# A change to a kernel

A Trainium2 kernel in raw Bass. Each change is traced through the code before it is run; then its result is given, and at the end why.

## The inputs

From the reference program:

~~~python
D_MODEL = 1024
BATCH = 1
SEQ = 1024
DEPTH = 1
DEC_BATCH = 8
DEC_SEQ = 4
PAST_LEN = 8192
PAGE_SIZE = 128
DN_HEADS = 6
DN_DK = 64
DN_DV = 64
DN_QK = DN_HEADS * DN_DK
DN_WIDTH = DN_HEADS * DN_DV
CONV_W = 4
ML_HEADS = 6
ML_DK = 64
ML_DV = 64
ML_QK = ML_HEADS * ML_DK
ML_WIDTH = ML_HEADS * ML_DV
S5_WIDTH = D_MODEL - DN_WIDTH - ML_WIDTH
S5_GROUP = 16
S5_GROUPS = S5_WIDTH // S5_GROUP
S5_P = 64
N_MEM = 256
X_HEADS = 4
X_HD = 128
X_WIDTH = X_HEADS * X_HD
D_FF = 4 * D_MODEL
CHUNK = 64
EPS = 1e-6
IN_SIZES = (DN_QK, DN_QK, DN_WIDTH, DN_HEADS, DN_HEADS, DN_WIDTH,
            ML_QK, ML_QK, ML_WIDTH, ML_HEADS, ML_HEADS, ML_WIDTH, S5_WIDTH)
P_IN = 2 * DN_QK + 2 * DN_WIDTH + 2 * DN_HEADS + 2 * ML_QK + 2 * ML_WIDTH + 2 * ML_HEADS + S5_WIDTH
CONV_CH = 2 * DN_QK + DN_WIDTH
kernel_name = 'hybrid_deltanet_mlstm_s5_decoder_step'
~~~

The reference program's inputs, by name, type and shape:

~~~text
x_prompt: float32 [1, 1024, 1024]
x_sample: float32 [8, 4, 1024]
mem_prompt: float32 [1, 256, 1024]
state_dn_conv: float32 [1, 8, 3, 1152]
state_dn_s: float32 [1, 8, 6, 64, 64]
state_ml_c: float32 [1, 8, 6, 64, 64]
state_ml_n: float32 [1, 8, 6, 64]
state_ml_m: float32 [1, 8, 6]
state_ssm_re: float32 [1, 8, 16, 64]
state_ssm_im: float32 [1, 8, 16, 64]
cache_mem_k: float32 [1, 8, 256, 4, 128]
cache_mem_v: float32 [1, 8, 256, 4, 128]
norm_mix: float32 [1, 1024]
w_in: float32 [1, 1024, 3352]
dn_conv_w: float32 [1, 4, 1152]
dn_a_log: float32 [1, 6]
dn_dt_bias: float32 [1, 6]
dn_norm: float32 [1, 64]
ml_i_bias: float32 [1, 6]
ml_f_bias: float32 [1, 6]
ml_norm: float32 [1, 64]
s5_lam_re: float32 [1, 16, 64]
s5_lam_im: float32 [1, 16, 64]
s5_log_dt: float32 [1, 16]
s5_b_re: float32 [1, 16, 64, 16]
s5_b_im: float32 [1, 16, 64, 16]
s5_c_re: float32 [1, 16, 16, 64]
s5_c_im: float32 [1, 16, 16, 64]
s5_d: float32 [1, 16, 16]
s5_w_glu: float32 [1, 256, 256]
s5_b_glu: float32 [1, 256]
w_out: float32 [1, 1024, 1024]
norm_x: float32 [1, 1024]
norm_mem: float32 [1, 1024]
w_xq: float32 [1, 1024, 512]
w_xk: float32 [1, 1024, 512]
w_xv: float32 [1, 1024, 512]
w_xo: float32 [1, 512, 1024]
norm_ff: float32 [1, 1024]
w_ff1: float32 [1, 1024, 4096]
w_ff2: float32 [1, 4096, 1024]
norm_final: float32 [1024]
~~~

## The kernel

This version passes the check below. Parts that the changes do not touch are left out, as marked.

~~~python
from contextlib import ExitStack
import numpy as np
import concourse.bass as bass
from concourse import mybir
F32 = mybir.dt.float32
ALU = mybir.AluOpType
ACT = mybir.ActivationFunctionType
AX = mybir.AxisListType
P = 128
D = 1024
KT = D // P
SEQ, DB, DS = 1024, 8, 4
T = SEQ + DB * DS
NB, BW = 3, T // 3
# ... lines 15 to 22 left out
UNITS, PRODUCTS = 8, 7
CONV = 9
EXT = SEQ + 3 + DB * (DS + 3)
CO = EXT - 3
ST = 8
# ... lines 28 to 58 left out
        self.eng, self.sem, self.n, self.reg, self.per = eng, sem, 0, None, 0
    def value(self):
        return self.n if self.reg is None else self.reg * self.per + self.n
    def __call__(self, ins, wait=True):
# ... lines 63 to 73 left out
def blk(b):
    return slice(b * BW, (b + 1) * BW)
# ... lines 76 to 82 left out
def build(nc, t, o, upto=9):
    ctx = ExitStack()
    with ctx:
# ... lines 86 to 92 left out
        def sem(name):
            if name not in sems:
                sems[name] = nc.alloc_semaphore(name=f"{name}_{stage[0]}")
            return sems[name]
# ... lines 97 to 105 left out
        cst = sb("cst", [P, 3 * 128])
# ... lines 107 to 109 left out
        qkv = feat[:, 14:14 + CONV, :]
        zg = feat[:, 14 + CONV:17 + CONV, :]
        rows = sb("rows", [P, 2, T])
# ... lines 113 to 119 left out
        ps = [ps_two[i // 2][:, (i % 2) * 512:(i % 2 + 1) * 512] for i in range(8)]
        ident, ones, heads = (cst[:, k * 128:(k + 1) * 128] for k in range(3))
        def pcol(name, k=0, n=1):
            return par[:, PC[name] + k:PC[name] + k + n]
        xv = regA[:, :].rearrange("p (k t) -> p k t", k=KT)
        hv = regH[:, :].rearrange("p (k t) -> p k t", k=KT)
        ring = [regW[:, s * KT * P:(s + 1) * KT * P] for s in range(3)]
# ... lines 127 to 132 left out
                return self.reg[:, self.at - cols:self.at]
        A = Carve(regA)
        BL = A(2 * ST * 128).rearrange("p (m n) -> p m n", m=2 * ST)
# ... lines 136 to 142 stand in the diff
        w_glu = more[:, 0:512].rearrange("p (n c) -> p n c", n=2)
        R6 = [zml[0:6, 10, :], qkv[0:6, 2, :], qkv[0:6, 3, :], qkv[0:6, 4, :], zml[0:6, 11, :], qkv[0:6, 5, :]]
        FIRST_SPLIT = 11
# ... lines 146 to 150 left out
        S = Carve(feat[:, 2:11, :].rearrange("p n t -> p (n t)"))
        BT = S(2 * ST * 128).rearrange("p (m n) -> p m n", m=2 * ST)
        Toep = S(16 * 128).rearrange("p (h s n) -> p h s n", h=2, s=ST)
        G = S(2 * ST * CC5).rearrange("p (c s n) -> p c s n", c=2, s=ST)
# ... lines 155 to 175 left out
        def const(name, ap):
            w = ap.shape[1] if len(ap.shape) == 2 else int(np.prod(ap.shape[1:]))
            return t["cst"][:, CC[name]:CC[name] + w]
        def spread(q, tile, name, k, j):
            w = 2 * CW if j < NC // 2 else DB * DS
            for h in range(2):
                src = scr[k, :, j * 2 * CW:j * 2 * CW + w].rearrange("(n h) t -> h n t", h=2)[h]
                q.dma_start(tile[j % 2][64 * h:64 * h + 64, :, 0:w], src.unsqueeze(0).to_broadcast([64, NP, w]))\
# ... lines 184 to 186 left out
        small = sb("small", [P, 16])
        M5 = sb("M5", [P, 3, DB * SB])
        cstate = sb("cstate", [P, CONV, 3 * DB])
# ... lines 190 to 196 stand in the diff
        TILES = [("u", 0), ("u", 1), ("g", 0), ("zg", 0), ("zg", 1), ("zg", 2)]
        for j in range(6):
            TILES += [("c", j), ("l", 9 + j) if j < 3 else ("l", j - 3)]
# ... lines 200 to 203 left out
        fills = [("bt", k) for k in range(4)] + [("u1", k) for k in range(4)] + [("u1s", k) for k in range(2)] + \
                [("u2", k) for k in range(4)] + [("u2s", 0), ("kf", 0), ("kf", 1)] + \
                [("S", r, c) for r in range(3) for c in range(2)] + [("Y", r, h) for r in range(3) for h in range(2)] + \
                [("y1", k) for k in range(4)] + [("y1s", k) for k in range(2)] + [("yo", k) for k in range(4)] + [("yos", 0)] + \
                [("gl", k) for k in range(6)]
# ... lines 209 to 212 left out
            return fills.index(f)
        def emptied(i):
            d = on_dve(fills[i])
# ... lines 216 to 230 stand in the diff
        def norms(n, b, j, b0, b1):
            then(n, b, "LS", j, b0, b1)
            if j != 1:
                then(n, b, "LD", j, b0, b1)
        for b, at_ in enumerate(((9, 1), (9, 2), (10, 0))):
            then(*at_, "HI", b)
            then(10, b, "LO", b)
            if b:
                then(10, b, "LD", 1, 2 * b - 2, b + 1)
# ... lines 240 to 246 stand in the diff
                elif j < 6:
                    norms(n + 1, 2, j, 0, 2)
                    norms(n + 2, 1 if j == 1 else 0, j, 2, 3)
        then(24, 0, "XT")
# ... lines 251 to 256 stand in the diff
                plan += [("B", n, b)] + after.get((n, b), [])
        assert [f for f in plan if f in fills] == fills
        def follow(parts):
# ... lines 260 to 262 left out
        def conv_tile(j):
            return TILES.index(("c", j))
        def power(t, c, k0, k1, n):
            return t[:, c, :, k0:k1].unsqueeze(3).to_broadcast([P, ST, k1 - k0, n])
        def lags(t, c, k):
            return t[:, c, :, :].unsqueeze(2).to_broadcast([P, ST, k, 16])
        def cube(t, k):
            return t[:, 0:ST * k * 16].rearrange("p (s k n) -> p s k n", s=ST, k=k)
        with nc.Block() as block:
# ... lines 272 to 283 stand in the diff
                    sp_.dma_start(ring[n % 3], t["w_in"][n]).then_inc(sem(f"w{n % 3}"), 16)
                    if n == 13:
                        sp_.wait_ge(sem("r_act"), 12)
                        sp_.wait_ge(sem("r_dve"), 6)
                        for q, src in enumerate((rows[0:6, 0, :], rows[32:38, 0, :], rows[64:70, 0, :], rows[96:102, 0, :],
                                                 rows[0:6, 1, :], R6[5])):
                            sp_.dma_start(scr[q], src).then_inc(sem("scr_in"), 16)
                    if n == 14:
                        sp_.wait_ge(sem("hend_ready"), 1 + len(ROUND))
                        sp_.dma_start(w_glu, t["w_glu"].rearrange("n p c -> p n c")).then_inc(sem("glu_w"), 16)
                        sp_.dma_start(o["hend"], hend[:, :, :, :]).then_inc(sem("out_s"), 16)
                sp_.wait_ge(sem("conv_ready"), CONV)
                for name, ap in (("colsel", colsel), ("causal", causal), ("causal4", causal4)):
                    sp_.dma_start(ap, const(name, ap)).then_inc(sem("k_in"), 16)
                sp_.dma_start(mvb[:, :, CW:CNW], const("headsum", headsum).rearrange("p (n m) -> p n m", n=NP)).then_inc(sem("k_in"), 16)
                sp_.wait_ge(sem("silu_ready"), 2 * CONV)
                for name, ap in (("below", below), ("headsum", headsum), ("seqs", seqs)):
                    sp_.dma_start(ap, const(name, ap)).then_inc(sem("k_in"), 16)
                sp_.dma_start(eye, const("eye", eye)).then_inc(sem("eye_in"), 16)
                sp_.wait_ge(sem("gemm"), turn(24, 2) + 1)
                sp_.wait_ge(sem("scr_in"), 6 * 16)
                spread(sp_, bcG, "g", 0, 0)
                spread(sp_, bcB, "b", 1, 0)
                sp_.wait_ge(sem("mend_ready"), 1)
                sp_.dma_start(o["mend"], mend[0:6, :]).then_inc(sem("out_s"), 16)
                sp_.wait_ge(sem("cnew_ready"), CONV)
                sp_.dma_start(o["cnew"], cnew[:, :, :]).then_inc(sem("out_s"), 16)
                sp_.wait_ge(sem("out_s"), 48)
            @block.gpsimd
            def _(pool):
                pool.memset(ext[:, 0:3], 0.0).then_inc(sem("ext_ready"), 1)
# ... lines 315 to 328 stand in the diff
                    lag = 16 * (LC - 1 - i)
                    for h in range(2):
# ... lines 331 to 333 left out
                for n in range(FIRST_SPLIT, NT_IN):
                    i = n - FIRST_SPLIT
                    pool.wait_ge(sem(f"w{n % 3}"), 16 * (n // 3 + 1))
                    if i >= 2:
                        pool.wait_ge(sem("gemm"), 3 * (n - 1))
                    pool.tensor_tensor(win_hi[i % 2], ring[n % 3], ones[:, 0:1].to_broadcast([P, KT * P]), ALU.mult).then_inc(sem("win_hi"), 1)
                    pool.wait_ge(sem("win_hi"), i + 1)
                    pool.tensor_tensor(win_lo[n % 3], ring[n % 3], win_hi[i % 2], ALU.subtract).then_inc(sem("win_lo"), 1)
# ... lines 342 to 365 stand in the diff
                        if i == 0:
                            pe.wait_ge(sem("in_lo"), (b + 1) * KT)
                        for k in range(KT):
                            hi, lo = (w[:, k * P:(k + 1) * P] for w in (win_hi[i % 2], win_lo[n % 3]))
                            pe.matmul(bank[:, 0:BW], hi, in_hi[:, k, blk(b)], start=(k == 0), stop=False)
                            pe.matmul(bank[:, 0:BW], hi, in_lo[:, k, blk(b)], start=False, stop=False)
                            ins = pe.matmul(bank[:, 0:BW], lo, in_hi[:, k, blk(b)], start=False, stop=(k == KT - 1))
# ... lines 373 to 379 stand in the diff
                    ins.then_inc(sem("gemm"), 1)
                def fill(*f):
# ... lines 382 to 384 left out
                    else:
                        pe.wait_ge(sem("root_ready"), NB)
                    return bank_of(i)
                def bt(q):
                    bank = fill("bt", q)
                    pe.wait_ge(sem("bl"), 1)
                    for r in range(4):
                        ins = pe.transpose(bank[:, r * P:(r + 1) * P], BL[:, 4 * q + r, :], ident)
# ... lines 393 to 399 stand in the diff
                    ins.then_inc(sem("fp"), 1)
                def u1s(q):
                    bank = fill("u1s", q)
# ... lines 403 to 406 left out
                def u2(q):
                    bank = fill("u2", q)
                    pe.wait_ge(*emptied(at("u1", 3)))
# ... lines 410 to 413 left out
                def u2s(_):
                    bank = fill("u2s", 0)
                    pe.wait_ge(*emptied(at("u1s", 1)))
# ... lines 417 to 422 left out
                def kf(q):
# ... lines 424 to 433 left out
                def S_(r, c):
                    bank = fill("S", r, c)
                    pe.wait_ge(*emptied(at("u2s", 0)))
# ... lines 437 to 480 left out
                def gl(i):
# ... lines 482 to 488 left out
                def LS_(j, b0, b1):
                    pe.wait_ge(sem("sqr_ready"), j + 1)
                    if j == 0:
                        pe.wait_ge(sem("root_ready"), NB)
                    for b in range(b0, b1):
# ... lines 494 to 496 left out
                        pe.matmul(ps[6 + i % 2][:, 0:BW], heads, ext[:, 3 + b * BW:3 + (b + 1) * BW],
                                  start=True, stop=True).then_inc(sem("l2_ps"), 1)
                follow({"B": B_, "bt": bt, "u1": u1, "u1s": u1s, "u2": u2, "u2s": u2s, "kf": kf, "S": S_, "Y": Y_,
                        "y1": y1, "y1s": y1s, "yo": yo, "yos": yos, "gl": gl, "LS": LS_})
            @block.scalar
            def _(act):
                step = Steps(act, sem("act_step"))
                act.wait_ge(sem("par_in"), 16)
                act.activation(sp[:, DT, :], pcol("ldt", 0, ST), ACT.Exp).then_inc(sem("trig"), 1)
                act.wait_ge(sem("angle"), 1)
                act.activation(sp[:, MAG, :], sp[:, LRD, :], ACT.Exp).then_inc(sem("trig"), 1)
                act.activation(sp[:, MAG8, :], sp[:, LRD, :], ACT.Exp, scale=float(LC)).then_inc(sem("trig"), 1)
                act.wait_ge(sem("angle"), 2)
# ... lines 510 to 536 stand in the diff
                        act.wait_ge(sem("r_dve"), 4)
                    if (kind, j, b) == ("l", 11, 0):
                        act.wait_ge(sem("r_act"), 12)
                        act.wait_ge(sem("mend_ready"), 1)
                    if kind != "c":
                        if kind == "l" and j < 9 and b == 0:
                            act.wait_ge(*emptied(at("yos", 0)))
                        dst = {"u": u, "zg": zg, "l": zml, "g": rows[:, 1:2, :]}[kind][:, j, blk(b)]
                        act.activation(dst, bank[:, 0:BW], ACT.Silu if kind == "zg" else ACT.Sigmoid if kind == "l" and j >= 9 else ACT.Copy)\
                           .then_inc(sem("evac"), 1)
# ... lines 547 to 551 left out
                    if b < 2:
                        act.activation(ext[:, 3 + b * BW:3 + (b + 1) * BW], ps[b][:, 0:BW], ACT.Copy).then_inc(sem("evac"), 1)
                    else:
                        act.activation(ext[:, 3 + 2 * BW:3 + SEQ], ps[b][:, 0:PB2], ACT.Copy).then_inc(sem("ext_ready"), 1)
                        act.activation(by_seq(ext[:, SEQ + 3:EXT], 7)[:, :, 3:7], by_seq(ps[b][:, PB2:BW]), ACT.Copy)\
                           .then_inc(sem("evac"), 1)
                def SI_(j):
# ... lines 559 to 567 left out
                    act.activation(qkv[:, j, 0:SEQ], acc[:, 0:SEQ], ACT.Silu).then_inc(sem("silu_ready"), 1)
                    act.activation(by_seq(qkv[:, j, SEQ:T]), by_seq(acc[:, SEQ + 3:SEQ + 3 + DB * 7], 7)[:, :, 0:DS],
                                   ACT.Silu).then_inc(sem("silu_ready"), 1)
                    if j < 6:
                        act.wait_ge(sem("silu_ready"), j * 2 + 2)
                        act.activation(ext[:, 3:3 + T], qkv[:, j, :], ACT.Square).then_inc(sem("sqr_ready"), 1)
# ... lines 574 to 583 left out
                def bt(q):
                    act.activation(BT[:, 4 * q:4 * q + 4, :], filled("bt", q)[:, :].rearrange("p (m n) -> p m n", m=4), ACT.Copy)\
                       .then_inc(sem("fa"), 1)
                def u1(q):
                    act.activation(U1[:, :, 2 * q:2 * q + 2, :].rearrange("p g i n -> p i g n"),
                                   filled("u1", q)[:, :].rearrange("p (i g n) -> p i g n", i=2, g=16), ACT.Copy).then_inc(sem("fa"), 1)
                def u1s(q):
                    act.activation(Us[:, :, 6 - 2 * q:8 - 2 * q, :].rearrange("p g i n -> p i g n"),
                                   filled("u1s", q)[0:8, :].rearrange("p (i g n) -> p i g n", i=2, g=16), ACT.Copy).then_inc(sem("fa"), 1)
                def u2(q):
                    act.activation(U2[:, 4 * q:4 * q + 4, 8:136], filled("u2", q)[:, :].rearrange("p (m n) -> p m n", m=4), ACT.Copy)\
                       .then_inc(sem("fa"), 1)
                def u2s(_):
# ... lines 597 to 599 left out
                def kf(q):
# ... lines 601 to 616 left out
                def GE_(_):
# ... lines 618 to 620 left out
                def gl(i):
                    act.activation(sig[i], filled("gl", i)[:, 0:BW], ACT.Sigmoid, bias=pcol("glu", i // NB)).then_inc(sem("fa"), 1)
                def XT_():
                    act.activation(small[:, 1:2], pcol("eps"), ACT.Exp).then_inc(sem("table"), 1)
                raw, bias, one = rows[:, 1, :], pcol("bias"), pcol("one")[0:6]
                w1, w2, w3, w4, w5 = R6[1:6]
                enext = R6[5]
                def R_(k):
                    if k == 0:
                        act.activation(small[0:6, 2:3], pcol("alog")[0:6], ACT.Exp).then_inc(sem("r_act"), 1)
                        step(act.activation(w1, raw[32:38, :], ACT.Abs, bias=bias[32:38]))
                        step(act.activation(w1, w1, ACT.Exp, scale=-1.0))
                        act.activation(w1, w1, ACT.Ln, bias=one).then_inc(sem("r_act"), 1)
                        act.activation(w2, raw[32:38, :], ACT.Relu, bias=bias[32:38]).then_inc(sem("r_act"), 1)
                        act.activation(w3, raw[64:70, :], ACT.Identity, bias=bias[64:70]).then_inc(sem("r_act"), 1)
                    if k == 2:
                        act.wait_ge(sem("r_dve"), 1)
                        act.activation(w1, raw[96:102, :], ACT.Identity, bias=bias[96:102]).then_inc(sem("r_act"), 1)
                        step(act.activation(w2, raw[96:102, :], ACT.Abs, bias=bias[96:102]))
                        step(act.activation(w2, w2, ACT.Exp, scale=-1.0))
                        act.activation(w2, w2, ACT.Ln, bias=one).then_inc(sem("r_act"), 1)
                        act.activation(rows[32:38, 0, :], raw[0:6, :], ACT.Sigmoid).then_inc(sem("r_act"), 1)
                        act.activation(rows[64:70, 0, :], rows[0:6, 0, :], ACT.Exp).then_inc(sem("r_act"), 1)
                    if k == 5:
                        act.wait_ge(sem("r_dve"), 3)
                        act.activation(rows[32:38, 1, :], w5, ACT.Exp).then_inc(sem("r_act"), 1)
# ... lines 647 to 650 left out
                        act.activation(rows[0:6, 1, :], w2, ACT.Exp).then_inc(sem("r_act"), 1)
                        act.wait_ge(sem("r_dve"), 6)
                        act.activation(rows[96:102, 1, :], w3, ACT.Exp).then_inc(sem("r_act"), 1)
# ... lines 654 to 656 left out
            def _(dve):
                step = Steps(dve, sem("dve_step"))
# ... lines 659 to 677 left out
                step(dve.tensor_tensor(Lp[:, 0, :, 1:2], S(MAG).unsqueeze(2), S(COS).unsqueeze(2), ALU.mult), wait=False)
                step(dve.tensor_tensor(Lp[:, 1, :, 1:2], S(MAG).unsqueeze(2), S(SIN).unsqueeze(2), ALU.mult), wait=False)
                tt2(S(X3), lr, lr, ALU.mult)
                tt2(S(X4), li, li, ALU.mult)
                step(dve.tensor_scalar(S(X1).unsqueeze(2), Lp[:, 0, :, 1:2], 1.0, None, ALU.subtract), wait=False)
                step(dve.tensor_copy(S(X2).unsqueeze(2), Lp[:, 1, :, 1:2]), wait=False)
# ... lines 684 to 702 left out
                def grow(t, last, q):
                    z = 1
                    while z < last:
                        zr, zi = (t[:, c, :, z:z + 1].to_broadcast([P, ST, z]) for c in range(2))
                        f = [x[:, 0:ST * z].rearrange("p (s l) -> p s l", s=ST) for x in q]
# ... lines 708 to 713 left out
                for k in range(3):
                    out = (F[:, 0, :, 1], F[:, 1, :, 1]) if k == 2 else b
                    step(product(out[0], out[1], a[0], a[1], a[0], a[1], [x[:, 0:ST] for x in quarter], 1))
# ... lines 717 to 738 stand in the diff
                    step(dve.tensor_tensor(q0, ar, br, ALU.mult), wait=False)
                    step(dve.tensor_tensor(q1, ai, bi, ALU.mult))
                    step(dve.tensor_tensor(out(0), q0, q1, ALU.subtract))
# ... lines 742 to 746 left out
                c16 = [S(k).unsqueeze(2).to_broadcast([P, ST, 16]) for k in (CR, CI)]
                f16 = [x[:, 0:ST * 16].rearrange("p (s n) -> p s n", s=ST) for x in quarter]
                step(product(Bb[:, 0], Bb[:, 1], braw[:, 0], braw[:, 1], c16[0], c16[1], f16, 1))
                blv = BL.rearrange("p (s c) n -> p c s n", c=2)
                six(lambda c: blv[:, c].rearrange("p s (k n) -> p s k n", k=LC), power(Lp, 0, 0, LC, 16), power(Lp, 1, 0, LC, 16),
                    lags(Bb, 0, LC), lags(Bb, 1, LC), LC, 1).then_inc(sem("bl"), 1)
                dve.wait_ge(sem("bl"), 1)
                six(lambda c: CL[:, c], power(Lp, 0, 0, LP, 16), power(Lp, 1, 0, LP, 16),
                    lags(craw, 0, LP), lags(craw, 1, LP), LP, -1).then_inc(sem("cl"), 1)
# ... lines 756 to 766 left out
                dve.wait_ge(*emptied(at("u2s", 0)))
# ... lines 768 to 771 left out
                def S_(r, c):
# ... lines 773 to 790 left out
                    dve.wait_ge(sem("dve_step"), step.n)
# ... lines 792 to 799 left out
                    dve.wait_ge(sem("dve_step"), step.n)
                    dve.wait_ge(sem("xs"), 2 + r)
                    for k in range(2):
                        ins = dve.tensor_copy(hend[:, k, s0:s1, 0:1], X[:, k, s0:s1, DB + CC5:DB + CC5 + 1])
                    ins.then_inc(sem("hend_ready"), 1)
# ... lines 805 to 811 stand in the diff
                    sample = by_seq(ext[:, SEQ + 3:EXT], 7)
                    step(dve.tensor_copy(sample[:, :, 0:3], by_seq(cstate[:, j, :], 3)))
                    step(dve.tensor_copy(cnew[:, j, 0:3], ext[:, SEQ:SEQ + 3]), wait=False)
# ... lines 815 to 822 left out
                def LO_(b):
                    dve.wait_ge(sem("gemm"), 3 * FIRST_SPLIT - 2 + b)
                    dve.wait_ge(sem("in_hi"), (b + 1) * KT)
                    for k in range(KT):
                        dve.tensor_tensor(in_lo[:, k, blk(b)], hv[:, k, blk(b)], in_hi[:, k, blk(b)], ALU.subtract).then_inc(sem("in_lo"), 1)
# ... lines 828 to 849 left out
                def GM_(_):
                    dve.wait_ge(*emptied(at("gl", 5)))
                    for n in range(2):
                        v = u[:, n, :]
                        dve.tensor_tensor(v, v, qkv[:, 6 + n, :], ALU.mult).then_inc(sem("glu_done"), 1)
                w1, w2, w3, w4, w5 = R6[1:6]
# ... lines 856 to 864 left out
                def R_(k):
                    if k == 1:
# ... lines 867 to 872 left out
                        step(dve.tensor_tensor_scan(g[:, 0:SEQ], chunk0, w1[:, 0:SEQ], 0.0, ALU.mult, ALU.add), wait=False)
                        step(dve.tensor_tensor_scan(g[:, SEQ:T], resets[0:6, :], w1[:, SEQ:T], 0.0, ALU.mult, ALU.add))
                        dve.sem_inc(sem("r_dve"), 1)
                    if k == 3:
# ... lines 877 to 881 left out
                        step(dve.tensor_tensor_scan(w2[:, 0:SEQ], chunk0, w1[:, 0:SEQ], 0.0, ALU.mult, ALU.add), wait=False)
# ... lines 883 to 888 left out
                    if k == 4:
                        dve.wait_ge(sem("r_act"), 7)
                        dve.memset(rows[:, 1, :], 0.0).then_inc(sem("r_dve"), 1)
# ... lines 892 to 894 left out
                        step(dve.scalar_tensor_tensor(w3, w3, -2.0794415416798357, w2, ALU.add, ALU.subtract), wait=False)
                        step(dve.tensor_tensor(w1, w2, w4, ALU.subtract))
                        step(dve.tensor_copy(rows[64:70, 1, :], w3), wait=False)
                        step(dve.tensor_copy(rows[96:102, 0, :], w1), wait=False)
                        before = by_chunk(w4)[:, 0:NC - 1, CW - 1:CW]
                        step(dve.tensor_copy(w2[:, 0:CW], w1[:, 0:CW]), wait=False)
                        step(dve.tensor_tensor(by_chunk(w2)[:, 1:NC, :], by_chunk(w1)[:, 1:NC, :],
                                               before.to_broadcast([6, NC - 1, CW]), ALU.add), wait=False)
# ... lines 903 to 905 left out
                        step(dve.tensor_tensor(by_chunk(w3), by_chunk(w3), chunk_end(w1), ALU.add), wait=False)
                        dve.tensor_tensor(by_seq(w3[:, SEQ:T]), by_seq(w3[:, SEQ:T]), seq_end(w1), ALU.add).then_inc(sem("r_dve"), 1)
                        step(dve.tensor_copy(mend[0:6, 0:1], w4[:, SEQ - 1:SEQ]))
                        dve.tensor_copy(mend[0:6, 1:1 + DB].unsqueeze(2), m5[2][:, :, DS:DS + 1]).then_inc(sem("mend_ready"), 1)
# ... lines 910 to 934 left out
        R, vn, Sd, kw, eL, sT = (mats(1)[0] for _ in range(6))
# ... lines 936 to 956 left out
        def full(bank, w=CW):
            return bank[:, 0:NP * w].rearrange("p (n m) -> p n m", n=NP)
        def third(bank, k, w=CW):
# ... lines 960 to 998 left out
        with nc.Block() as block:
            @block.sync
            def _(q):
# ... lines 1002 to 1041 left out
            def _(pool):
                pool.wait_ge(sem("eye_in"), 16)
                def D_(c):
# ... lines 1045 to 1048 left out
                    pool.tensor_tensor(kbt[c % 6][:, :, 0:W(c)], qkv[:, 3:6, tokens(c)], bc(bcB, c), ALU.mult).then_inc(sem("kb"), 1)
                def R_(c):
# ... lines 1051 to 1055 left out
                    pool.tensor_tensor(qe[c % 2], qkv[:, 0:3, tokens(c)], bc(bcE, c), ALU.mult).then_inc(sem("kq"), 1)
# ... lines 1057 to 1071 left out
                pool.tensor_tensor(S8, S8, last_of(bcE).unsqueeze(3).to_broadcast([P, DB, NP, CW]), ALU.mult).then_inc(sem("s_decay"), 1)
            @block.tensor
            def _(pe):
# ... lines 1075 to 1131 left out
                def K_(c):
# ... lines 1133 to 1135 left out
                    turned(ps[4], qkv[:, 6:9, tokens(c)], W(c)).then_inc(sem("tok"), 1)
# ... lines 1137 to 1144 left out
                def V_(c):
                    pe.wait_ge(sem(f"pd{c % 2}"), ev(c, L))
                    pe.wait_ge(sem("r"), c + 1)
                    triple(ps[6], U[c % 4], R).then_inc(sem("Vp"), 1)
# ... lines 1149 to 1244 left out
                triple(ps[1], U[0], R).then_inc(sem("Vp"), 1)
# ... lines 1246 to 1257 left out
            def _(act):
# ... lines 1259 to 1269 left out
                def T_piece(c):
                    if c >= 4:
                        act.wait_ge(sem("Vp"), c - 3)
                    act.activation(U[c % 4], eye.unsqueeze(1).to_broadcast([P, NP, CW]), ACT.Copy).then_inc(sem("ueye"), 1)
# ... lines 1274 to 1276 left out
                def O_(c):
                    act.wait_ge(sem("dSp"), c + 1)
                    act.activation(qkv[:, 0:3, tokens(c)], third(ps[7], 0), ACT.Copy).then_inc(sem("oo"), 1)
# ... lines 1280 to 1307 left out
            def _(dve):
# ... lines 1309 to 1360 left out
                def R_(c):
                    dve.wait_ge(sem("Rp"), c + 1)
                    dve.wait_ge(sem("kv"), c + 1)
                    dve.tensor_tensor(R, vb[c % 4], full(ps[6]), ALU.subtract).then_inc(sem("r"), 1)
# ... lines 1365 to 1411 left out
                dve.tensor_tensor(R, vb[0], full(ps[0]), ALU.subtract).then_inc(sem("r"), 1)
                dve.wait_ge(sem("nd"), c + 1)
                last = bc(bcW, c)[:, :, DS - 1::DS].rearrange("p n b -> p b n")
                dve.tensor_tensor(CN8, CN8, last.unsqueeze(3).to_broadcast([P, DB, NP, CNW]), ALU.mult).then_inc(sem("c_decay"), 1)
# ... lines 1416 to 1450 left out
        squares = [qkv[:, 3 + k, :] for k in range(6)]
# ... lines 1452 to 1487 left out
        o_hi = [tile_at(25), place["rows"] + 4 * T, tile_at(10), spot]
# ... lines 1489 to 1497 left out
        NG = UNITS * PRODUCTS
# ... lines 1499 to 1519 left out
        def summed(u_, p, q):
            if p == 2:
                return (sem("w_sum"), 8 * (u_ - 1) + 6 + q + 1) if u_ else (sem("w_sum0"), q + 1)
            return sem("w_sum"), 8 * u_ + 2 * (p - 4) + q + 1
# ... lines 1524 to 1567 left out
        with nc.Block() as block:
            @block.sync
            def _(q):
# ... lines 1571 to 1579 left out
                def x_block(b):
                    q.dma_start(xv[:, :, blk(b)], t["xT"][:, :, blk(b)]).then_inc(sem(f"xr{b}"), 16)
# ... lines 1582 to 1594 left out
                for b in range(DB):
                    q.dma_start(kc[b], t["ck"][:, b, :]).then_inc(sem(f"kc{b}"), 16)
                    if b % 2 and b > 1:
                        n = b // 2 - 1
                        q.dma_start(qkv[:, 3 + n, 0:1024], t["w_xo2"][n]).then_inc(sem(f"wx{n}"), 16)
                q.dma_start(qkv[:, 6, 0:1024], t["w_xo2"][3]).then_inc(sem("wx3"), 16)
# ... lines 1601 to 1607 left out
                for u_ in range(1, UNITS):
                    for k, p in ((0, 0), (1, 0), (6, 5), (7, 5), (4, 4), (5, 4), (2, 6), (3, 6)):
                        q.wait_ge(*low_done(2 * ((u_ - 1) * PRODUCTS + p) + k % 2))
                        if k // 2 in (0, 2):
                            q.wait_ge(*summed(u_ - 1, 4 if k < 2 else 6, k % 2))
                        q.dma_start(RAW[k], t["w_ff"][u_, k]).then_inc(sem(f"rw{k}"), 16)
                for n, (cols, tiles) in enumerate(((slice(0, HALF), 0), (slice(HALF, HALF + TQ), KT), (slice(HALF + TQ, T), 2 * KT))):
                    for k in range(0, KT, 2):
                        q.wait_ge(sem("f_h"), tiles + k + 2)
                        q.dma_start(o["yT"][:, k:k + 2, cols], xv[:, k:k + 2, cols]).then_inc(sem("y_out"), 16)
# ... lines 1618 to 1620 left out
            def _(pool):
                def halves(i, hi, lo, raw):
                    pool.tensor_tensor(hi, raw, ones[:, 0:1].to_broadcast([P, KT * P]), ALU.mult).then_inc(sem("wo_hi"), 1)
# ... lines 1624 to 1654 left out
            def _(pe):
# ... lines 1656 to 1658 left out
                for j in range(6):
                    if j == 3:
                        pe.wait_ge(sem("m_sum"), KT - 1)
                        pe.matmul(ps[7][:, 0:NMEM], ones, msq[0], start=True, stop=True).then_inc(sem("m_ps"), 1)
# ... lines 1663 to 1700 left out
                def gemm(i, w, kt, rhs):
# ... lines 1702 to 1711 left out
                def norm(r, b):
                    pe.wait_ge(sem("n_sum"), (r * NB + b + 1) * KT)
                    pe.matmul(ps[norm_bank(r, b)][:, 0:BW], ones, nsum, start=True, stop=True).then_inc(sem("n_ps"), 1)
# ... lines 1715 to 1883 left out
            def _(act):
                def mixed_square(j):
                    act.activation(squares[j], mixed[j], ACT.Square).then_inc(sem("mix_sq"), 1)
# ... lines 1887 to 1899 left out
                act.activation(root[:, 0:NMEM], ps[7][:, 0:NMEM], ACT.Sqrt, bias=pcol("eps"), scale=1.0 / D).then_inc(sem("m_root"), 1)
# ... lines 1901 to 1908 left out
                def x_high(b, k):
                    act.wait_ge(sem("n_h"), b * KT + k + 1)
                    act.activation(mixed_hi[k][:, blk(b)], hv[:, k, blk(b)], ACT.Copy).then_inc(sem("x_hi"), 1)
# ... lines 1912 to 1923 left out
                def square(r, b, n):
# ... lines 1925 to 1928 left out
                    act.activation(nsq[i % 2], xv[:, n, blk(b)], ACT.Square).then_inc(sem("n_sq"), 1)
                def norm_root(r, b):
# ... lines 1931 to 1933 left out
                    act.activation(root, ps[norm_bank(r, b)][:, 0:BW], ACT.Sqrt, bias=pcol("eps"), scale=1.0 / D).then_inc(sem("n_root"), 1)
                def evac_q(b, n):
                    act.wait_ge(sem("gg"), Q0 + b * XH + n + 1)
                    act.activation(qT[:, n, blk(b)], ps[(Q0 + b * XH + n) % 3][:, 0:BW], ACT.Copy).then_inc(sem("ge"), 1)
# ... lines 1938 to 1993 left out
                def high(b, k):
                    act.wait_ge(sem("n_h"), (NB + b) * KT + k + 1)
                    act.activation(V_HI[k // 4][:, k % 4, EARLY[b]], hv[:, k, EARLY[b]], ACT.Copy).then_inc(sem("h_hi"), 1)
# ... lines 1997 to 2078 left out
                for n in range(NG - 1):
                    p, after, ahead = n % PRODUCTS, n and read_by_act(n - 1), n + 2 < NG
# ... lines 2081 to 2136 left out
            def _(dve):
# ... lines 2138 to 2543 left out
def lay_out(x):
# ... lines 2545 to 2567 left out
    qkv = np.concatenate([part["q"], part["k"], part["v"]], 1)
# ... lines 2569 to 2572 left out
    a["w_in"] = tiles(np.concatenate(cols, 1), P)
# ... lines 2574 to 2585 left out
    def put(name, v, rows=slice(0, P)):
# ... lines 2587 to 2638 left out
    ins = {k: nc.dram_tensor(f"{k}_in", v.shape, F32, kind="ExternalInput").ap() for k, v in arrays.items()}
# ... lines 2640 to 2663 left out
~~~

## The check

Each version is built for the chip and then run in the instruction-level simulator with its race detector on. The run must end, and the outputs must be finite and agree with the reference within bounds. A version can fail by a data race, a semaphore race, a deadlock, NaN or inf, wrong values, a read of memory that it has not written, or a refusal by the build. The simulator fills memory that was never written with NaN and refuses most reads of bytes that still belong to an earlier tile. The race detector takes semaphore waits and drains, with what follows from them, as order. Queue order serves between TensorE's matmuls and transposes, except in the row-tile case below; on another engine it does not order a compute instruction's write after an earlier compute instruction's read, whatever the distance. It also counts as data races, when nothing orders them, two engines on one PSUM bank and 32-partition quadrant, reads included; two matmuls from different row tiles of one tiling mode into one bank and quadrant; and two Pool instructions in which different Q7 cores both read or both write the same 16 partitions, the cores being counted from each operand's start partition. A wait on an engine's compute instruction covers its earlier compute instructions. Most reads of SBUF or PSUM bytes last written under another tensor's name are refused, padding included.

## Change 1, to the kernel above

~~~diff
--- before.py
+++ after.py
@@ -136,7 +136,8 @@
         tA, tB = A(ST * LP * 16), A(ST * LP * 16)
         CL = A(2 * ST * LP * 16).rearrange("p (c s k o) -> p c s k o", c=2, s=ST, k=LP)
         decay = A(ST * CC5).rearrange("p (s c) -> p s c", s=ST)
-        braw, craw, Bb = (A(2 * ST * 16).rearrange("p (c s n) -> p c s n", c=2, s=ST) for _ in range(3))
+        Bb = A(2 * ST * 16).rearrange("p (c s n) -> p c s n", c=2, s=ST)
+        braw, craw = (rows[:, 0, k * 256:(k + 1) * 256].rearrange("p (c s n) -> p c s n", c=2, s=ST) for k in range(2))
         U1 = regA[:, 0:2048].rearrange("p (g i n) -> p g i n", g=16, i=LC)
         Ysb = regA[:, 0:16 * 136].rearrange("p (g n) -> p g n", g=16)
         sig = [qkv[:, 6 + k // NB, blk(k % NB)] for k in range(6)]
@@ -190,7 +191,7 @@
         cnew = sb("cnew", [P, CONV, 3 + 3 * DB])
         mend = sb("mend", [P, 1 + DB])
         DT, LRD, TH, MAG, SIN, COS, KR, CR, CI, X1, X2, X3, X4, INV, MAG8, Z1, Z2 = range(17)
-        for n in ("par_in cst_in x0 x1 x2 sq_sum table sq_ready ss_ps root_ready h_ready w0 w1 w2 gemm evac dve_step act_step "
+        for n in ("par_in cst_in x0 x1 x2 w_gain raw_evac sq_sum table sq_ready ss_ps root_ready h_ready w0 w1 w2 gemm evac dve_step act_step "
                   "bc_in h0_in us_zero toep_zero toep_in angle trig bl cl tables fp fa fv xs ext_ready conv_ready "
                   "win_hi win_lo in_hi in_lo silu_ready glu_w gelu glu_done sqr_ready l2_ps l2_root l2_done rows_in r_act r_dve mend_ready cnew_ready hend_ready out_s scr_in").split():
             sem(n)
@@ -216,15 +217,14 @@
             return sem("fv" if d else "fa"), sum(on_dve(f) == d for f in fills[:i + 1])
         def bank_of(i):
             return ps[3 + i % 3]
-        after = {(2, 0): [("bt", 0), ("bt", 1)], (2, 1): [("bt", 2), ("bt", 3)], (2, 2): [("u1", 0), ("u1", 1)],
-                 (3, 0): [("u1", 2), ("u1", 3), ("R", 0)], (3, 1): [("u1s", 0), ("u1s", 1)], (3, 2): [("u2", 0), ("u2", 1)],
-                 (4, 0): [("u2", 2), ("u2", 3), ("R", 1)], (4, 1): [("u2s", 0), ("kf", 0)], (4, 2): [("kf", 1)],
-                 (5, 0): [("S", 0, 0), ("S", 0, 1), ("R", 2)], (5, 1): [("S", 1, 0), ("S", 1, 1)], (5, 2): [("S", 2, 0), ("S", 2, 1)],
-                 (6, 0): [("R", 3)],
+        after = {(3, 0): [("R", 0)], (3, 1): [("bt", 0), ("bt", 1)], (3, 2): [("bt", 2), ("bt", 3), ("u1", 0)],
+                 (4, 0): [("u1", 1), ("u1", 2), ("u1", 3), ("R", 1)], (4, 1): [("u1s", 0), ("u1s", 1), ("u2", 0)], (4, 2): [("u2", 1), ("u2", 2), ("u2", 3)],
+                 (5, 0): [("u2s", 0), ("kf", 0), ("kf", 1), ("R", 2)], (5, 1): [("S", 0, 0), ("S", 0, 1)], (5, 2): [("S", 1, 0), ("S", 1, 1)],
+                 (6, 0): [("S", 2, 0), ("S", 2, 1), ("R", 3)],
                  (7, 0): [("Y", 0, 0), ("Y", 0, 1), ("R", 4)], (7, 1): [("Y", 1, 0), ("Y", 1, 1)], (7, 2): [("Y", 2, 0), ("Y", 2, 1)],
                  (8, 0): [("y1", 0), ("y1", 1)], (8, 1): [("y1", 2), ("y1", 3)], (8, 2): [("y1s", 0), ("y1s", 1)],
                  (9, 0): [("yo", 0), ("yo", 1), ("R", 5)], (9, 1): [("yo", 2)], (9, 2): [("yo", 3), ("yos", 0)],
-                 (11, 2): [("GE", 0)], (13, 0): [("gl", 0), ("gl", 1)], (14, 0): [("gl", 2), ("gl", 3)],
+                 (13, 0): [("gl", 0), ("gl", 1)], (14, 0): [("gl", 2), ("gl", 3)],
                  (15, 0): [("gl", 4), ("gl", 5)], (15, 1): [("GM", 0)]}
         def then(n, b, *piece):
             after.setdefault((n, b), []).append(piece)
@@ -240,7 +240,9 @@
         for n, (kind, j) in enumerate(TILES):
             if kind == "c":
                 then(n, 2, "CV", j)
-                then(n + 1, 0, "SI", j)
+                then(n + 1, 2 if j == 2 else 0, "SI", j)
+                if j == 2:
+                    then(n + 1, 2, "GE", 0)
                 if j == 2:
                     norms(n + 2, 0, j, 0, 2)
                     norms(n + 2, 1, j, 2, 3)
@@ -251,6 +253,8 @@
         OPENING = [(0, 0), (1, 0), (0, 1), (1, 1), (0, 2), (1, 2)]
         def turn(n, b):
             return OPENING.index((n, b)) if n < 2 else n * NB + b
+        def evacuated(i):
+            return (sem("raw_evac"), i + 1) if i < 6 else (sem("evac"), i - 5)
         plan = [("B", n, b) for n, b in OPENING]
         for n in range(2, NT_IN):
             for b in range(NB):
@@ -272,12 +276,14 @@
             @block.sync
             def _(sp_):
                 sp_.dma_start(par[:, :], t["par"]).then_inc(sem("par_in"), 16)
-                for b in range(NB):
+                def x_block(b):
                     sp_.dma_start(xv[:, :, blk(b)], t["xT"][:, :, blk(b)]).then_inc(sem(f"x{b}"), 16)
-                    if b == 0:
-                        sp_.dma_start(cst[:, :], t["cst"][:, 0:384]).then_inc(sem("cst_in"), 16)
-                    if b < 2:
-                        sp_.dma_start(ring[b], t["w_in"][b]).then_inc(sem(f"w{b}"), 16)
+                sp_.dma_start(ring[0], t["w_in"][0]).then_inc(sem("w0"), 16)
+                x_block(0)
+                sp_.dma_start(cst[:, :], t["cst"][:, 0:384]).then_inc(sem("cst_in"), 16)
+                sp_.dma_start(ring[1], t["w_in"][1]).then_inc(sem("w1"), 16)
+                x_block(1)
+                x_block(2)
                 for n in range(2, NT_IN):
                     if n >= 3:
                         sp_.wait_ge(sem("gemm"), turn(n - 3, 2) + 1)
@@ -315,14 +321,20 @@
                 pool.memset(Us[:, :, 0:4, :], 0.0).then_inc(sem("us_zero"), 1)
                 pool.memset(Us[:, :, 8:12, :], 0.0).then_inc(sem("us_zero"), 1)
                 pool.memset(Toep, 0.0).then_inc(sem("toep_zero"), 1)
+                def with_gain(n):
+                    w = ring[n].rearrange("p (k m) -> p k m", k=KT)
+                    pool.wait_ge(sem(f"w{n}"), 16)
+                    pool.tensor_tensor(w, w, pcol("mix", 0, KT).unsqueeze(2).to_broadcast([P, KT, P]), ALU.mult).then_inc(sem("w_gain"), 1)
+                pool.wait_ge(sem("par_in"), 16)
+                with_gain(0)
                 pool.dma_start(R6[0][:, 0:SEQ], t["cmask"]).then_inc(sem("rows_in"), 16)
                 pool.dma_start(above, t["cst"][:, CC["above"]:CC["above"] + 6 * CW].rearrange("p (l m) -> p l m", l=6)).then_inc(sem("h0_in"), 16)
                 pool.dma_start(h0[:, :, :, :], t["h0"]).then_inc(sem("h0_in"), 16)
                 pool.dma_start(resets[:, :], t["resets"]).then_inc(sem("h0_in"), 16)
                 pool.dma_start(cstate[:, :, :], t["cstate"]).then_inc(sem("h0_in"), 16)
-                pool.wait_ge(sem("h_ready"), NB * KT)
                 pool.dma_start(braw, t["s5_b"]).then_inc(sem("bc_in"), 16)
                 pool.dma_start(craw, t["s5_c"]).then_inc(sem("bc_in"), 16)
+                with_gain(1)
                 pool.wait_ge(sem("toep_zero"), 1)
                 pool.wait_ge(*emptied(at("kf", 1)))
                 for i in range(LC):
@@ -342,24 +354,27 @@
             @block.tensor
             def _(pe):
                 pe.wait_ge(sem("par_in"), 16)
-                for k in range(12):
+                for k in range(17):
                     pe.matmul(ps[7][0:120, 0:120], par[:, 0:120], par[:, 0:120], start=True, stop=True)
-                pe.wait_ge(sem("cst_in"), 16)
-                for k in range(KT):
-                    pe.wait_ge(sem("sq_ready"), k + 1)
-                    ins = pe.matmul(ps[5][:, 0:BW], ones, hv[:, k, blk(0)], start=(k == 0), stop=(k == KT - 1))
-                ins.then_inc(sem("ss_ps"), 1)
                 def summed(b):
-                    pe.wait_ge(sem("sq_sum"), 7 * b)
+                    pe.wait_ge(sem("cst_in"), 16)
+                    pe.wait_ge(sem("sq_sum"), 7 * (b + 1))
                     pe.matmul(ps[5 + b][:, 0:BW], ones, qkv[:, 2, blk(b)], start=True, stop=True).then_inc(sem("ss_ps"), 1)
                 def B_(n, b):
-                    if (n, b) in ((1, 0), (1, 1)):
-                        summed(b + 1)
                     if b == 0:
                         pe.wait_ge(sem(f"w{n % 3}"), 16 * (n // 3 + 1))
                     bank = ps[turn(n, b) % 3]
                     if turn(n, b) >= 3:
-                        pe.wait_ge(sem("evac"), turn(n, b) - 2)
+                        pe.wait_ge(*evacuated(turn(n, b) - 3))
+                    if n < 2:
+                        pe.wait_ge(sem("w_gain"), n + 1)
+                        pe.wait_ge(sem(f"x{b}"), 16)
+                        for k in range(KT):
+                            if n == 1 and k == 4:
+                                summed(b)
+                            ins = pe.matmul(bank[:, 0:BW], ring[n][:, k * P:(k + 1) * P], xv[:, k, blk(b)], start=(k == 0), stop=(k == KT - 1))
+                        ins.then_inc(sem("gemm"), 1)
+                        return
                     if n >= FIRST_SPLIT:
                         i = n - FIRST_SPLIT
                         pe.wait_ge(sem("win_lo"), i + 1)
@@ -373,7 +388,7 @@
                         ins.then_inc(sem("gemm"), 1)
                         return
                     for k in range(KT):
-                        if n == 0:
+                        if n == 2:
                             pe.wait_ge(sem("h_ready"), b * KT + k + 1)
                         ins = pe.matmul(bank[:, 0:BW], ring[n % 3][:, k * P:(k + 1) * P], hv[:, k, blk(b)],
                                         start=(k == 0), stop=(k == KT - 1))
@@ -393,7 +408,7 @@
                     ins.then_inc(sem("fp"), 1)
                 def u1(q):
                     bank = fill("u1", q)
-                    pe.wait_ge(sem("evac"), 2 * NB)
+                    pe.wait_ge(sem("raw_evac"), 2 * NB)
                     for r in range(4):
                         i, half = 2 * q + r // 2, r % 2
                         ins = pe.transpose(bank[:, r * P:(r + 1) * P], u[:, half, LC - 1 - i:SEQ:LC], ident)
@@ -510,27 +525,29 @@
                 act.activation(sp[:, SIN, :], sp[:, SIN, :], ACT.Sin).then_inc(sem("trig"), 1)
                 act.activation(sp[:, COS, :], sp[:, COS, :], ACT.Sin).then_inc(sem("trig"), 1)
                 act.activation(small[:, 1:2], pcol("eps"), ACT.Sqrt).then_inc(sem("table"), 1)
-                def squares(b):
+                def squares(b, k0=0, k1=KT):
                     act.wait_ge(sem(f"x{b}"), 16)
-                    for k in range(KT):
+                    for k in range(k0, k1):
                         act.activation(hv[:, k, blk(b)], xv[:, k, blk(b)], ACT.Square).then_inc(sem("sq_ready"), 1)
                 def in_root(b):
                     act.wait_ge(sem("ss_ps"), b + 1)
                     act.activation(qkv[:, 1, blk(b)], ps[5 + b][:, 0:BW], ACT.Sqrt, bias=pcol("eps"), scale=1.0 / D)\
                        .then_inc(sem("root_ready"), 1)
                 squares(0)
+                squares(1, 0, 4)
                 in_root(0)
-                squares(1)
+                squares(1, 4)
                 squares(2)
                 in_root(1)
+                in_root(2)
                 def HI_(b):
                     act.wait_ge(sem("fp"), at("y1s", 1) + 1)
                     for k in range(KT):
                         act.activation(in_hi[:, k, blk(b)], hv[:, k, blk(b)], ACT.Copy).then_inc(sem("in_hi"), 1)
                 def B_(n, b):
                     kind, j = TILES[n]
-                    if (n, b) == (1, 1):
-                        in_root(2)
+                    if n < 2:
+                        return
                     act.wait_ge(sem("gemm"), turn(n, b) + 1)
                     bank = ps[turn(n, b) % 3]
                     if (kind, j, b) == ("l", 10, 0):
@@ -717,22 +734,42 @@
                     a, b = b, a
                 step(dve.memset(F[:, 0, :, 0:1], 1.0), wait=False)
                 step(dve.memset(F[:, 1, :, 0:1], 0.0))
-                def add_in(b, k):
+                def square_sum(b):
                     total = qkv[:, 2, blk(b)]
-                    i = (b - 1) * 7 + k
-                    dve.wait_ge(sem("sq_ready"), b * KT + k + 1)
-                    if k > 1:
-                        dve.wait_ge(sem("sq_sum"), i - 1)
-                    dve.tensor_tensor(total, hv[:, 0, blk(b)] if k == 1 else total, hv[:, k, blk(b)], ALU.add).then_inc(sem("sq_sum"), 1)
-                for b in range(NB):
+                    for k in range(1, KT):
+                        i = b * 7 + k
+                        dve.wait_ge(sem("sq_ready"), b * KT + k + 1)
+                        if k > 1:
+                            dve.wait_ge(sem("sq_sum"), i - 1)
+                        dve.tensor_tensor(total, hv[:, 0, blk(b)] if k == 1 else total, hv[:, k, blk(b)], ALU.add).then_inc(sem("sq_sum"), 1)
+                def inverse_root(b):
                     dve.wait_ge(sem("root_ready"), b + 1)
                     step(dve.reciprocal(qkv[:, 0, blk(b)], qkv[:, 1, blk(b)]))
-                    for k in range(KT):
+                def raw_evac(n, b):
+                    dve.wait_ge(sem("gemm"), turn(n, b) + 1)
+                    dve.tensor_tensor(u[:, n, blk(b)], ps[turn(n, b) % 3][:, 0:BW], qkv[:, 0, blk(b)], ALU.mult).then_inc(sem("raw_evac"), 1)
+                def normed(b, k0, k1):
+                    for k in range(k0, k1):
                         dve.scalar_tensor_tensor(hv[:, k, blk(b)], xv[:, k, blk(b)], pcol("mix", k), qkv[:, 0, blk(b)],
                                                  ALU.mult, ALU.mult).then_inc(sem("h_ready"), 1)
-                        if b < 2 and k:
-                            add_in(b + 1, k)
+                square_sum(0)
+                inverse_root(0)
+                raw_evac(0, 0)
+                raw_evac(1, 0)
+                square_sum(1)
+                normed(0, 0, 4)
+                inverse_root(1)
+                raw_evac(0, 1)
+                raw_evac(1, 1)
+                square_sum(2)
+                normed(0, 4, KT)
+                inverse_root(2)
+                raw_evac(0, 2)
+                raw_evac(1, 2)
+                normed(1, 0, KT)
+                normed(2, 0, KT)
                 dve.wait_ge(sem("h_ready"), NB * KT)
+                dve.wait_ge(sem("gemm"), 2 * NB)
                 dve.wait_ge(sem("bc_in"), 32)
                 def six(out, ar, ai, br, bi, k, n):
                     q0, q1 = cube(tA, k), cube(tB, k)
@@ -805,7 +842,7 @@
                 def CV_(j):
                     w = [par[:, PC["conv"]:PC["conv"] + CONV * 4].rearrange("p (j t) -> p j t", t=4)[:, j, k:k + 1]
                          for k in range(4)]
-                    dve.wait_ge(sem("evac"), conv_tile(j) * 3 + 3)
+                    dve.wait_ge(*evacuated(conv_tile(j) * 3 + 2))
                     dve.wait_ge(sem("ext_ready"), j + 2)
                     if j:
                         dve.wait_ge(sem("silu_ready"), j * 2)
~~~

### Trace

1. Diff in order.
- `braw, craw` leave the `regA` carve for `rows[:, 0, 0:256]` and `[256:512]`; `Bb` stays in `regA`.
- New semaphores `w_gain`, `raw_evac`.
- `after`: fills (banks 3 to 5) move later. `("R",0)` stays in slot (3,0) but now precedes every fill. `GE` leaves the table.
- `SI` of conv tile 2 moves from (11,0) to (11,2), with `GE` behind it.
- `evacuated(i)`: `raw_evac` for turns 0..5, `evac` from turn 6.
- SP: opening DMAs reordered.
- Pool: `with_gain(0/1)` scales `ring[0]`, `ring[1]` in place; the `h_ready` wait goes.
- PE: 17 warm-up matmuls on `ps[7]`; sums through `summed(b)` into `ps[5+b]`; tiles 0 and 1 multiply `xv`; `h_ready` waits move to n == 2; `u1` waits on `raw_evac`.
- ACT: squares split, roots moved, evacuation of n < 2 dropped.
- DVE: `square_sum`, `inverse_root`, `raw_evac`, `normed`; new wait `gemm >= 6`; `CV` wait re-based.

2. Sizes. ST*16*2 = 8*16*2 = 256, and two of these take columns 0..511 of a 1056-column row. The rearrange gives [P,2,8,16], the old shape. `regA` use shrinks.

3. Does anything touch `rows[:,0]` between the DMA and the DVE reads? The "g" tile goes to `rows[:, 1:2, :]`. ACT `R_(0)` writes w1..w3 and `small` only. The first writers of row 0 are in DVE's `R_(1)` and ACT's `R_(2)`. DVE reads both tiles after `dve.wait_ge(sem("bc_in"), 32)`. The reads of `craw` are the q0 and q1 products in `six`; `step(...)` on q1 waits, and that wait covers q0. `R_(2)` waits `r_dve >= 1`. The tensor name is `rows` throughout, so the ownership rule is kept.

4. Algebra. Before: sum of w * (x * mix * inv). After: (w * mix) @ x, then times `qkv[:, 0, blk(b)]`, which is per token and equal on all partitions because `ones` spreads the sum. `mix` is [P, KT], broadcast over m in `p (k m)`, matching `pcol("mix", k)` in `normed`. The value is unchanged up to rounding.

5. Ring hazards. Pool waits `w0 >= 16`, multiplies in place, incs `w_gain` to 1; PE waits `w_gain >= n + 1`. Reloading ring[0] at n = 3 waits `gemm >= turn(0,2)+1 = 5`; n = 4 waits 6. Both follow PE's `w_gain` waits, so neither the gain write nor Pool's wait on `w0`/`w1` can meet the second load. Pool operands are in SBUF only, in place on the same partitions.

6. Opening by hand. Turn 0 (0,0) in ps0. Turn 1 (1,0) in ps1, and at k == 4 `summed(0)` waits `sq_sum >= 7`, writes ps5, `ss_ps` = 1. ACT has run squares(0) and half of squares(1), then `in_root(0)`. DVE: `inverse_root(0)`, `raw_evac(0,0)` on gemm 1, `raw_evac(1,0)` on gemm 2. Turn 2 in ps2. Turn 3 in ps0 waits `raw_evac >= 1`; at k == 4 `summed(1)` waits `sq_sum >= 14`, supplied by `square_sum(1)`, which needs sq_ready 16 from ACT after `in_root(0)`. Turn 4 waits 2, turn 5 waits 3. `raw_evac(0,1)` needs root_ready 2, from ss_ps 2 inside turn 3. `summed(2)` in turn 5 waits 21; `square_sum(2)` runs after `raw_evac(1,1)`, gemm 4. No cycle. The raw_evac order 00,10,01,11,02,12 equals turns 0..5.

7. Does the interleaved sum spoil an open accumulation? It goes to ps5, ps6 or ps7 while the open group is in ps0..2. The Trainium skill's PSUM page says a `first_mm` clears bits only in its own bank and written quadrants. Closed.

8. Counts after the opening. Turn 6 waits `evacuated(3)` = raw_evac 4; turn 9 waits `evacuated(6)` = evac 1, the first ACT evacuation. `CV` for tile 6: `evacuated(20)` = evac 15; turns 6..20 are 15 evacuations. `gemm` still rises once per turn, so its constants hold. `h_ready` rises b-major: block 0 k 0..3, then 4..7, then blocks 1 and 2, matching `b * KT + k + 1`.

9. DVE writes over its own reads. `normed(0,0,4)` overwrites squares read by `square_sum(0)`; `inverse_root(0)` ends in a `step` wait that covers them. The same holds for blocks 1 and 2. In `square_sum`, i - 1 = b*7 + k - 1 is exactly the previous add's count.

10. `regA` reuse: BL, tA, tB and Bb cover `xv`. Readers are PE turns 0..5 (`gemm >= 6`), ACT squares (`sq_ready` 24 in `square_sum(2)`) and DVE's normed (`h_ready >= 24`). All closed.

11. Fill banks. The first fills sit in ps3..5 and `fill` waits `root_ready >= NB`, so ACT's read of ps5 is over. `u1` waits `raw_evac >= 6` before reading `u`. DVE stands on `emptied(at("u2s", 0))` before its pieces; ACT reaches u2s at (5,0) without needing DVE's `R_(1)`. Then ACT's `R_(2)` waits r_dve 1, which DVE can supply. No cycle in the printed lines.

12. `("R",0)` on ACT used to follow u1 fills, hence `bl`; now it follows B(3,0). It writes qkv[0:6, 2..4, :]. The squared-sum use of qkv 2 is ordered by `in_root` waiting `ss_ps` 3. Whether a DVE scratch such as `quarter` lies in qkv 3 or 4 is in lines left out. Its read of `rows[:,1]` follows the (2,2) evacuation with the (3,0) evacuation and one small Exp between. No printed wait names that read, and the distance is shorter than before. This remains an open risk.

13. SI of tile 2 at (11,2): its Square still precedes the norms at (12,0), and DVE's CV 3 at (12,2) still waits `silu_ready` 6. It writes qkv 2 (w1) after ACT's `mend_ready` wait at ("l", 11, 0). `GE` at (11,2) stays before gl at (13,0).

14. Weighing. No counted wait disagrees and no cycle appears. The riskiest new access is PE's reading of `xv` while DVE later carves `regA`, closed by `dve.wait_ge(sem("gemm"), 2 * NB)`. What remains is the earlier `R_(0)` of step 12; if it fails, it fails as a data race. The forecast is a pass.

Verdict before the run: it passes the check (chance of passing: 75 in 100).

### Result

The version failed with a data race.

~~~text
RaceCondition: Single-core race (core 0)
READ(rows) without proper synchronization with prior op WRITE(rows) which is Activation instruction #35, but this READ is only synchronized with Activation instructions through #34.
Prior Instruction I-2361 : ACT Activation wait:S[gemm_0]>=8 out=[dt.float32@rows_set+1408:[[2112, 128], [1, 352]]] in=[dt.float32@ps0_set+512:[[1024, 128], [1, 352]], 0, 1, 0] func=ActivationFunctionType.Copy  update:S[evac_0]++1
Current Instruction I-2367 : ACT Activation out=[dt.float32@feat_set+16896:[[27456, 6], [1, 1056]]] in=[dt.float32@rows_set+68640:[[2112, 6], [1, 1056]], dt.float32@par_set+3946:[[120, 6], [1, 1]], 1, 0] func=ActivationFunctionType.Abs  update:S[act_step_0]++1
~~~

## Trying a fix

Step 12 found this fault. The prior write, #35, waits `gemm_0 >= 8`: the (2,1) copy into `rows[:, 1]`. The current read is the `Abs` of `R_(0)`. Turn 9 carries only `evac >= 1`, hence order through #34; a repair must cover both (2,1) and (2,2).

~~~diff
--- before.py
+++ after.py
@@ -218,5 +218,5 @@
         def bank_of(i):
             return ps[3 + i % 3]
-        after = {(3, 0): [("R", 0)], (3, 1): [("bt", 0), ("bt", 1)], (3, 2): [("bt", 2), ("bt", 3), ("u1", 0)],
+        after = {(3, 1): [("bt", 0), ("bt", 1)], (3, 2): [("bt", 2), ("bt", 3), ("u1", 0), ("R", 0)],
                  (4, 0): [("u1", 1), ("u1", 2), ("u1", 3), ("R", 1)], (4, 1): [("u1s", 0), ("u1s", 1), ("u2", 0)], (4, 2): [("u2", 1), ("u2", 2), ("u2", 3)],
                  (5, 0): [("u2s", 0), ("kf", 0), ("kf", 1), ("R", 2)], (5, 1): [("S", 0, 0), ("S", 0, 1)], (5, 2): [("S", 1, 0), ("S", 1, 1)],
~~~

After the move, ACT has waited for `gemm >= 12` before `R_(0)`. PE's turn 11 follows `evac >= 3`, which covers the (2,2) copy and those before it. PE's `bt` fills also carry `bl`, so the old order against the DVE's table work returns. `R_(0)` still precedes `R_(1)`, and no count changes. The opening has not been simulated beyond this read, so a second race in left-out lines remains possible. A pass is more likely than not. Chance of passing: 76 in 100.

The patched version passed the check.

The run confirms that this access no longer races; the patched version was not run on a chip. The patch cures the fault with real order, though with more than the read needs: `R_(0)` now also follows `bl`, the `bt` fills, the fill `("u1", 0)` and two more tile turns, (3,1) and (3,2). It gives up the slot (3,0). A wait for `evac` 3 at the head of `R_(0)` would be narrower.

## Why change 1 failed

The deciding rule is the message's: ACT's own queue does not order this read after an earlier write. In the passing kernel ACT first waited for `("u1", 3)`. Likely its bank reuse waited for the evacuation of `("u1", 0)`, issued after block 2's; the body of `fill` is not printed in full.

On a chip this is unclear. The Trainium skill's VectorE page gives stale same-engine reads between consecutive instructions, a ScalarE case included. Here at least two instructions intervene.

The trace in hindsight. Step 12 reached the place and left it. It wrote "No printed wait names that read" and then "This remains an open risk", and step 14 forecast a pass over it. It compared distance ("shorter than before") instead of tracing which `evac` count ACT could know. The printed `pe.wait_ge(*evacuated(turn(n, b) - 3))` gave that count, and the new `after` put no fill between (2,0) and `("R", 0)`.

Step 12 named the (2,2) block; the message names (2,1), and both were uncovered. Its other suspicion, a DVE scratch in qkv 3 or 4, is not settled by the patched version, because the move also places `R_(0)` after `bl`. Recounted, steps 5 and 8 hold: reload waits 5 and 6, and `evac` 15 for turns 6 to 20.

To carry over. When a change moves pieces in an issue plan, take each piece, moved or left in place, and count which completions its engine still knows of before it reads what that engine wrote earlier, or overwrites what that engine wrote or read. In this checker ACT queue order is no substitute for that wait.
